# A change to a kernel

A Trainium2 kernel in raw Bass. Each change is traced through the code before it is run; then its result is given, and at the end why.

## The inputs

From the reference program:

~~~python
D_MODEL = 1024
BATCH = 1
SEQ = 512
DEPTH = 1
EPS = 1e-6
D_FF = 2816
N_MOD = 9
GLA_HEADS = 4
GLA_DK = D_MODEL // 2
GLA_DV = D_MODEL
GLA_HK = GLA_DK // GLA_HEADS
GLA_HV = GLA_DV // GLA_HEADS
GLA_RANK = 16
GLA_TAU = 16.0
GLA_CHUNK = 64
FOX_HEADS = 16
FOX_HD = D_MODEL // FOX_HEADS
FOX_W = FOX_HEADS * FOX_HD
Q_BLOCK = 128
SPLITS = (GLA_DK, GLA_DK, GLA_DV, GLA_RANK, GLA_DV, FOX_W, FOX_W, FOX_W, FOX_HEADS, D_MODEL, D_MODEL)
IN_COLS = 2 * GLA_DK + 2 * GLA_DV + GLA_RANK + 3 * FOX_W + FOX_HEADS + 2 * D_MODEL
NSA_HEADS = 8
NSA_GROUPS = 2
NSA_HPG = NSA_HEADS // NSA_GROUPS
NSA_DH = 64
CMP_STRIDE = 16
CMP_LEN = 2 * CMP_STRIDE
CMP_HIDDEN = 128
SEL_BLOCK = 64
SEL_TOPK = 16
WINDOW = 512
NSA_QBLOCK = 64
FORCE_BONUS = 1e4
RET_HEADS = 8
RET_DK = 64
RET_DV = 64
RET_CHUNK = 128
ROPE_BASE = 10000.0
NEG = -1e30
NSA_QW = NSA_HEADS * NSA_DH
NSA_KVW = NSA_GROUPS * NSA_DH
RET_QW = RET_HEADS * RET_DK
RET_VW = RET_HEADS * RET_DV
IN_W = sum(IN_WIDTHS)
def setup_inputs(seed=0):
    out = dict(first_inputs(seed))
    for name, value in second_inputs(seed + 1).items():
        if name != "x":
            out[name + "_2"] = value
    return out
def setup_inputs(seed=0):
    import zlib
    import numpy as np
    out = dict(_drawn_inputs(seed))
    spreads = {}
    factors = {'g_post': 2.71,
     'b_a': 4.386,
     'b_f': 56.464,
     'g_gla': 4.439,
     'ada_b_2': 4.115,
     'norm1_w_2': 6.657,
     'norm2_w_2': 5.734,
     'cmp_k_pe_2': 25.947,
     'cmp_v_pe_2': 38.864,
     'ret_norm_w_2': 27.466,
     'norm3_w_2': 23.212,
     'final_norm_w_2': 8.629}
    for name, (base, spread) in spreads.items():
        noise = np.random.default_rng([zlib.crc32(name.encode()), seed]).standard_normal(out[name].shape)
        drawn = base * np.exp(spread * noise) if base else spread * noise
        out[name] = __import__('jax').numpy.asarray(drawn.astype(out[name].dtype))
    for name, factor in factors.items():
        out[name] = (out[name] * factor).astype(out[name].dtype)
    return out
~~~

## The kernel

This version passes the check below. Parts that the changes do not touch are left out, as marked.

~~~python
from contextlib import ExitStack
import numpy as np
import concourse.bass as bass
from concourse import mybir
ALU = mybir.AluOpType
ACT = mybir.ActivationFunctionType
AX = mybir.AxisListType
F32 = mybir.dt.float32
F32R = mybir.dt.float32r
BF16 = mybir.dt.bfloat16
P = 128
D = 1024
T = 512
DF = 2816
KT = D // P
FT = DF // P
TT = T // P
# ... lines 18 to 22 left out
NC = T // 16 - 1
LEVELS = (128, 64, 32, 16, 8, 4, 2)
COLS = {}
def _cols(names):
    at = 0
# ... lines 28 to 37 left out
def plan(stages):
    out, c, m = [], 0, 0
    for kind, n in stages:
        out.append((kind, c, m, n))
        if kind == "ffn":
            c += FFN_SLABS
            m += 2 * FT + KT + 1
        elif kind == "mix1":
            c += 1 + 6 * HG + 4 * FP + 3 * KT + KT
            m += 1 + 6 * HG + 4 * FP + 3 * KT + KT
        elif kind == "mix2":
            c += 6 + 1 + 4 * NP + 4 * NP + 4 + KT + KT
            m += 6 + 1 + 4 * NP + 4 * NP + 4 + 2 * KT + KT
    return out, c
STAGES = [("ffn", 0), ("mix1", 0), ("ffn", 1), ("ffn", 2), ("mix2", 0), ("ffn", 3)]
LAST = len(STAGES)
def _counts(n):
    return [sum(n[:i]) for i in range(len(n))]
RING = 4
SPARE = 2
TWO = [False, True, True, True, False, False, False]
PLAIN = [0, 7, 6, 7, 7, 6, 7]
SPLIT = [KT - t if t else 0 for t in PLAIN]
EVENTS = _counts([1, 4, 4, 4, 2, 2, 2])
# ... lines 62 to 64 left out
class Chain:
    def __init__(self, engine, sem):
        self.engine, self.sem, self.base, self.k, self.per, self.i = engine, sem, 0, 0, 0, 0
    def link(self, instruction):
        instruction.then_inc(self.sem, 1)
        self.k += 1
        self.engine.wait_ge(self.sem, self.base + self.k + self.per * self.i)
    def enter(self, i, per):
        self.base, self.k, self.per, self.i = self.base + self.k, 0, per, i
    def leave(self, runs):
        assert self.k == self.per, f"{self.k} links in the body, {self.per} said"
        self.base, self.k, self.per, self.i = self.base + self.per * runs, 0, 0, 0
def spare_slabs():
# ... lines 78 to 83 stand in the diff
    return RING + SPARES.index(c) % SPARE if not n and c in SPARES else turn(c, n) % RING
# ... lines 85 to 92 stand in the diff
    return before
def build(nc, A, stages=STAGES, last=True):
    phases, n_slabs = plan(stages)
    ds = bass.ds
    with ExitStack() as ctx:
        def sem(name):
            return ctx.enter_context(nc.semaphore(name))
        cursor = [nc.sbuf_base + (-nc.sbuf_base) % 64]
        def sb(name, shape, dt=F32):
            size = int(np.prod(shape[1:])) * {BF16: 2}.get(dt, 4)
# ... lines 103 to 114 left out
        raw, wl = [], []
        wh = []
        def slab_buffers(s):
            at = cursor[0]
# ... lines 119 to 127 left out
        ones = sb("ones", [P, P])
# ... lines 129 to 161 left out
        lmask = sb("lmask", [P, len(LEVELS) + 1, P], mybir.dt.int32)
        segm = sb("segm", [P, T])
# ... lines 164 to 219 left out
        w1 = sb("w1", [P, 2, 16, P])
# ... lines 221 to 231 left out
        causal = sb("causal", [P, T])
        cmask = sb("cmask", [P, TT, NC])
        cvalid = sb("cvalid", [P, TT])
        loop_at = cursor[0]
        craw = sb("craw", [P, 2, T])
        cpe = sb("cpe", [P, 2, 32])
        cab = sb("cab", [P, 2, 2, T])
        chid = sb("chid", [P, 2, 2, NC])
        w2 = sb("w2", [P, 2, 64])
# ... lines 241 to 279 left out
        acc = [ctx.enter_context(nc.psum_tensor(f"bank{b}", [P, T], F32)) for b in range(2)]
        pair = ctx.enter_context(nc.psum_tensor("pair", [P, 2, T], F32))
        SC0, SC1 = pair[:, 0], pair[:, 1]
        ST, SC2, TP, OV = (ctx.enter_context(nc.psum_tensor(f"bank{b}", [P, T], F32)) for b in range(4, 8))
        SC = [SC0, SC1]
        TB = [TP, ST]
        HALF = T // 2
        def halves(h):
            return slice(HALF * h, HALF * (h + 1))
        def scratch(n):
            return (SC0, OV)[n % 2][:, 0:HALF]
        raw_in = [sem(f"raw_in{s}") for s in range(RING + SPARE)]
        hi_done, lo_done = sem("hi_done"), sem("lo_done")
# ... lines 293 to 304 left out
        sx_added = sem("sx_added")
        sx_done, s_sum, std_done = sem("sx_done"), sem("s_sum"), sem("std_done")
        rcol_done, rstd_done = sem("rcol_done"), sem("rstd_done")
        y_done, u_done, hh_done, h_done = sem("y_done"), sem("u_done"), sem("hh_done"), sem("h_done")
        x_done, post_ready = sem("x_done"), sem("post_ready")
        prodhi, prodlo = sem("prodhi"), sem("prodlo")
        out_ready = sem("out_ready")
        m1_in = sem("m1_in")
# ... lines 313 to 326 left out
        m2_in, n_pe, n_hid, n_act = sem("m2_in"), sem("n_pe"), sem("n_hid"), sem("n_act")
# ... lines 328 to 332 left out
        r_sq, r_var, r_std, r_g, r_hi, r_lo = (sem(f"r_{z}") for z in ("sq", "var", "std", "g", "hi", "lo"))
# ... lines 334 to 336 left out
        def lin(c, n=0, i=0):
            return c + n * i if n else c
        def stage_of(kind, n):
            return STAGES.index((kind, n))
        heads = {}
        for _, _, m, _ in phases:
            heads[m], heads[m + 1] = SC2, TP
        def bank(m):
            return heads.get(m, acc[m % 2])
        def tile_evacuated(eng, m, n=0, i=0):
            eng.wait_ge(acc_free[m % 2], lin(m // 2 + 1, n // 2, i))
        block = ctx.enter_context(nc.Block())
        @block.sync
        def _(sp):
            W = A["slabs"]
            for c in range(RING):
                sp.dma_start(raw[c][:], W[c]).then_inc(raw_in[c], 16)
            def fetch(c):
# ... lines 355 to 372 stand in the diff
                    sp.dma_start(A["out"][:, n, halves(h)], y[:, n, halves(h)]).then_inc(out_sent[0], 16)
            sp.wait_ge(out_sent[0], 16 * (KT + KT // 2))
        @block.gpsimd
# ... lines 376 to 386 stand in the diff
                            pool.wait_ge(sx_added, done + n - 1)
# ... lines 388 to 407 stand in the diff
            def high(c, n=0, i=0):
                if c >= n_slabs and not n:
                    return
                s = slot(c, n)
                act.wait_ge(raw_in[s], lin(landed(c, n), 16 * (n // RING), i))
                nc.scalar.activation(wh[s][:], raw[s][:], ACT.Copy).then_inc(hi_done, 1)
            def step(c, n=0, i=0, ahead=True):
                act.wait_ge(slab_done, lin(c + 1, n, i))
                if ahead:
                    high(c + RING - 1, n, i)
            def table(func):
                nc.scalar.activation(tick[0:1, 0:1], epsc[0:1, 0:1], func)
            def ada_load(e, n=0, i=0):
                if e >= 2:
                    act.wait_ge(ada_acc, lin(2 * (e - 1), 2 * n, i))
                piece = A["ada"][ds(lin(e + ADA0, n, i), 1)].rearrange("a p z k -> p (a z) k")
                act.dma_start(adaw[:, e % 2], piece).then_inc(ada_in[e % 2], 16)
            def std(ev, col, n=2, sums=None):
# ... lines 426 to 434 stand in the diff
            def out_tiles(b, c, m, per):
                nxt = c + KT * per
                table(ACT.Sqrt)
# ... lines 438 to 443 stand in the diff
                        src = acc[(m + t) % 2][:]
                    else:
                        tile_evacuated(act, m + t)
                        src = x[:, t]
                    nc.scalar.activation(sq[:, t % 2] if t else ssacc[:], src, ACT.Square).then_inc(sq_done, 1)
                    if TWO[b]:
# ... lines 450 to 457 stand in the diff
                    act.wait_ge(ssadd, SSADD[b] + 5)
                if not TWO[b]:
                    tile_evacuated(act, m + t0 + half)
                elif half:
                    act.wait_ge(slab_done, c)
                else:
                    act.wait_ge(half_done, b)
                for t in range(t0, KT):
                    src = bk[:, halves(t - t0)] if TWO[b] else x[:, t, hc]
                    nc.scalar.activation(sq[:, t % 2, hc], src, ACT.Square).then_inc(sqh_done, 1)
                if TWO[b]:
                    for t in range(t0, KT):
                        ins = nc.scalar.activation(y[:, t, hc], bk[:, halves(t - t0)], ACT.Identity, scale=post_g[:, t:t + 1])
                    ins.then_inc(acc_free[(m + t0 + half) % 2], 1)
            def new_squares(b, half, tiles=range(KT)):
                for n in tiles:
                    act.wait_ge(x_done, 16 * (b - 1) + 8 * half + n + 1)
                    nc.scalar.activation(y[:, n, halves(half)], x[:, n, halves(half)], ACT.Square).then_inc(sx_done, 1)
            def boundary(b, c, m, per, func):
                ev = EVENTS[b]
# ... lines 478 to 499 stand in the diff
                    split_h(b, 1)
                else:
                    out_halves(b, c, m, 1)
                    std(ev + 1, 2)
            def ffn(c, m, f):
                def unit(c, m, n, i, j, loads, z=0):
                    act.wait_ge(slab_done, lin(c + 1, n, i))
                    if n:
                        high(c + 3, n, i)
                    act.wait_ge(acc_free[(m + 1) % 2], lin((m + 1) // 2, n // 2, i))
                    nc.scalar.activation(sg[:], (acc[m % 2] if n else bank(m))[:], ACT.Silu).then_inc(acc_free[m % 2], 1)
                    if not n and z:
                        high(c + 3)
                    act.wait_ge(slab_done, lin(c + 2, n, i))
                    if n:
                        high(c + 4, n, i)
# ... lines 516 to 523 left out
                for first, end, _, work, load in ADA_RUNS[f]:
                    if first == end - 1:
                        for u in range(2):
                            j = 2 * first + u
                            unit(c + 2 * j, m + 2 * j, 0, 0, j, [e0 + j + 2] if load else [], first + u)
                    else:
                        with act.Fori(first, end) as i:
                            for u in range(2):
                                unit(c + 2 * u, m + 2 * u, 4, i, 2 * i + u, [e0 + u + 2] if load else [])
                b = stage_of("ffn", f) + 1
                out_tiles(b, c + 2 * FT, m + 2 * FT, 3)
                boundary(b, c + FFN_SLABS, m + 2 * FT, 3, ACT.Exp if f == 0 else ACT.Sigmoid if f == 2 else ACT.Silu)
            def leave(dst, m, func=ACT.Copy, **kw):
# ... lines 537 to 545 stand in the diff
                tile_evacuated(act, m)
                chain.link(nc.scalar.activation(nar2[32:48, :], nar[32:48, :], ACT.Identity,
                                                bias=cols[32:48, COLS["b_f"]:COLS["b_f"] + 1]))
                chain.link(nc.scalar.activation(nar[32:48, :], nar2[32:48, :], ACT.Abs))
                c, m = c + 1, m + 1
                gla_key(c, m, 0)
                for h in range(HG):
                    act.wait_ge(la_ready, h + 1)
                    b = COLS["b_a"] + h
                    nc.scalar.activation(lax[:, h], (SC0, SC1, OV, ST)[h][:], ACT.Identity, bias=cols[:, b:b + 1]).then_inc(la_x, 1)
# ... lines 556 to 566 left out
                for i in range(HG):
                    gla_head(c + 6 * i, m + 6 * i, i, i < HG - 1, () if i == 0 else (0, 1))
                    if i == 0:
                        act.wait_ge(la_done, 1)
                        act.dma_start(A["fneg_dram"], fneg16[32:48, :]).then_inc(f_stored, 16)
# ... lines 572 to 574 left out
                act.dma_start(tri[:], A["tri"]).then_inc(m1_in, 16)
# ... lines 576 to 585 left out
                act.dma_start(silu_c[:], A["cvec"].rearrange("(o b) d -> o b d", o=1).to_broadcast([P, 2, D])).then_inc(c_in, 16)
# ... lines 587 to 629 left out
            def gla_head(c, m, i, ahead, values=(0, 1)):
# ... lines 631 to 639 left out
                nc.scalar.activation(ac1[:], ST[:, 0:2 * P], ACT.Copy).then_inc(g_cross_out, 1)
# ... lines 641 to 672 left out
            def fox_pair(c, m, i, u, slabs):
# ... lines 674 to 690 left out
                    if n == 1 and slabs > 1:
                        act.dma_start(fneg[1 - u][:], forget_rows(i + 1)).then_inc(fneg_in, 16)
                for z in range(behind, slabs):
                    fox_step(c, m, (z + 3) % 4, i + (z > 0), u if z == 0 else 1 - u)
# ... lines 695 to 703 stand in the diff
                        nc.scalar.activation(dst, acc[(m + u) % 2][:], ACT.Copy).then_inc(n_kh, 1)
                    else:
                        leave(dst, m + u)
                step(c + 6)
                nc.scalar.activation(gt24[:], acc[(m + 6) % 2][0:24, :], ACT.Sigmoid).then_inc(acc_free[(m + 6) % 2], 1)
                for kv in range(2):
                    for g in range(2):
                        z = 2 * kv + g
                        act.wait_ge(n_hid, z + 1)
                        nc.scalar.activation(chid[:, kv, g], (SC0, SC1, SC2, TP)[z][:, 0:NC], ACT.Silu).then_inc(n_act, 1)
                act.wait_ge(n_cw, 1)
                nc.scalar.activation(kct[:, 0:NC], ST[:, 0:NC], ACT.Copy).then_inc(n_kc, 1)
# ... lines 716 to 725 left out
                for dst, name in ((rcos, "rcos"), (rsin, "rsin"), (rrot, "rrot"), (rblk, "rblk")):
                    act.dma_start(dst[:], A[name]).then_inc(r_in, 16)
# ... lines 728 to 747 left out
            def nsa_pair(c, m, i, slabs):
# ... lines 749 to 783 left out
                if slabs == 4:
                    act.wait_ge(slab_done, lin(c + 5, 4, i))
# ... lines 786 to 803 left out
            def ret_pair(c, m, i, last_pair):
                def among(z):
                    if not last_pair:
                        ret_step(c, m, z, i + 1)
                    else:
                        step(c + 4 + z, 4, i)
                        leave(sgb2[:, 4 + z], m + 4 + z, ACT.Sigmoid)
# ... lines 811 to 830 left out
            act.dma_start(cols[:], A["cols"]).then_inc(cols_in, 16)
            act.dma_start(silu_c[:, 0], A["cvec"][0:1].to_broadcast([P, D])).then_inc(c_in, 16)
            act.dma_start(ident[:], A["ident"]).then_inc(const_in, 16)
            act.dma_start(x[:], A["xt"]).then_inc(x_in, 16)
            act.dma_start(wa2[:], A["w_a2"]).then_inc(const_in, 16)
            for g in range(ADA0):
                act.dma_start(ada0[:, g], A["ada"][g]).then_inc(ada0_in[g], 16)
# ... lines 838 to 843 left out
            for n in range(KT):
                nc.scalar.activation(y[:, n], x[:, n], ACT.Square).then_inc(sx_done, 1)
# ... lines 846 to 854 left out
            for n in range(1, KT, 2):
                act.wait_ge(out_ready, KT + n + 1)
                act.dma_start(A["out"][:, n, halves(1)], y[:, n, halves(1)]).then_inc(out_sent[1], 16)
            act.wait_ge(out_sent[1], 16 * KT // 2)
        @block.vector
        def _(dve):
            V = nc.vector
            chain = Chain(dve, dve_chain)
            def modulation(rows, b, at):
                V.scalar_tensor_tensor(rows, rows, 1.0, silu_c[:, b], ALU.mult, ALU.mult,
                                       accum_out=mod[:].rearrange("p b j -> p (b j)")[:, ds(at, 1)])\
                    .then_inc(ada0_acc if isinstance(at, int) and at < 2 * ADA0 else ada_acc, 1)
            def ada_sum(e, b, n=0, i=0):
                s = e % 2
                dve.wait_ge(ada_in[s], lin(16 * (e // 2 + 1), 8 * n, i))
                for z in range(2):
                    modulation(adaw[:, s, z], b, lin(2 * (e + ADA0) + z, 2 * n, i))
            def ada_bias(b, first, n):
                at = COLS[("b_ada1", "b_ada2")[b]] + first
                part = mod[:, b, first:first + n]
                chain.link(V.tensor_tensor(part, part, cols[:, at:at + n], ALU.add))
            def recip(ev, col, n=2):
                dve.wait_ge(std_done, ev + 1)
                V.reciprocal(rcol[:, col:col + n], rcol[:, col:col + n]).then_inc(rcol_done, 1)
            def pre(p):
                b, v = PRE_MOD[p]
# ... lines 881 to 887 stand in the diff
                if TWO[p]:
                    dve.wait_ge(x_done, 16 * (p - 1) + 8 * half + 8)
                def u(n):
                    V.scalar_tensor_tensor(scratch(n), x[:, n, hc], pre_a[:, n:n + 1], rows[:, HALF:T], ALU.mult, ALU.mult)\
                        .then_inc(u_done, 1)
                for pair in range(0, KT, 2):
                    for n in (pair, pair + 1):
                        if pair:
                            dve.wait_ge(h_done, done + n - 1)
                        u(n)
                    for n in (pair, pair + 1):
# ... lines 899 to 904 stand in the diff
                for t in range(PLAIN[b] + half + 1):
                    tile_evacuated(dve, m + t)
                if half:
                    dve.wait_ge(h_done, 16 * b + 8)
                def scaled(n):
                    V.tensor_tensor(scratch(n), y[:, n, hc], rows[:, HALF:T], ALU.mult).then_inc(y_done, 1)
                for pair in range(0, KT, 2):
                    for n in (pair, pair + 1):
                        if pair:
                            dve.wait_ge(x_done, done + n - 1)
                        scaled(n)
                    for n in (pair, pair + 1):
                        dve.wait_ge(y_done, done + n + 1)
                        V.tensor_tensor(x[:, n, hc], x[:, n, hc], scratch(n), ALU.add).then_inc(x_done, 1)
            def set_post(b, v, half, gain, ready=False):
# ... lines 920 to 924 left out
                    last = V.tensor_scalar(post_g[:], gate, half, None, ALU.mult)
                if ready:
                    last.then_inc(post_ready, 1)
# ... lines 928 to 933 stand in the diff
                        V.scalar_tensor_tensor(x[:, t], acc[(m + t) % 2][:], post_g[:, t:t + 1], x[:, t], ALU.mult, ALU.add)\
                            .then_inc(acc_free[(m + t) % 2], 1)
                    if t < len(pieces):
# ... lines 937 to 942 left out
            def out_halves(b, c, m, half):
                t0, q = PLAIN[b], m + PLAIN[b] + half
                if half:
                    dve.wait_ge(slab_done, c)
                else:
                    dve.wait_ge(half_done, b)
                for t in range(t0, KT):
                    xt = x[:, t, halves(half)]
                    ins = V.scalar_tensor_tensor(xt, acc[q % 2][:, halves(t - t0)], post_g[:, t:t + 1], xt, ALU.mult, ALU.add)
# ... lines 952 to 966 stand in the diff
                    for half in range(2):
                        out_halves(b, c, m, half)
                        recip(ev + half, 2 * half)
                        if b < LAST:
                            norm_h(b, half, ev + half, (SC1, ST)[half])
                        else:
                            final(half, ev + half, (SC1, ST)[half])
            def final(half, ev, rows):
                dve.wait_ge(rstd_done, ev + 1)
                for n in range(KT):
                    V.scalar_tensor_tensor(y[:, n, halves(half)], x[:, n, halves(half)],
                                           cols[:, COLS["final"] + n:COLS["final"] + n + 1], rows[:, HALF:T],
                                           ALU.mult, ALU.mult).then_inc(out_ready, 1)
            def ffn(c, m, f):
                def unit(c, m, n, i, j, pieces, b):
                    for e in pieces:
                        ada_sum(e, b, n // 2, i)
                    dve.wait_ge(slab_done, lin(c + 2, n, i))
# ... lines 985 to 1012 left out
            def mix1(c, m, _):
                dve.wait_ge(m1_in, 32)
# ... lines 1015 to 1141 left out
            def fox_pair(m, i, u, ahead):
                dve.wait_ge(fneg_in, 16 * i + 16)
                dve.wait_ge(m1_in, 48)
# ... lines 1145 to 1168 left out
                    if ahead and n in (5, 7):
                        fox_low(m, n // 7, i + 1, 1 - u)
                dve.wait_ge(f_hi, i + 1)
                j = ds(i, 1)
# ... lines 1173 to 1181 stand in the diff
                    for g in range(2):
                        for half in range(2):
                            h = slice(64 * half, 64 * (half + 1))
                            src = craw[h, kv] if g == half else (OV, ST)[kv][h, :]
                            V.tensor_tensor(cab[h, kv, g, 0:16 * NC].rearrange("p (n l) -> p n l", l=16),
                                            src[:, 16 * half:16 * (NC + half)].rearrange("p (n l) -> p n l", l=16),
                                            cpe[h, kv:kv + 1, 16 * half:16 * half + 16].to_broadcast([64, NC, 16]), ALU.add)\
# ... lines 1189 to 1191 left out
                for z, dst in enumerate((vstok, vwtok)):
                    dve.wait_ge(n_vT, z + 1)
                    V.tensor_copy(dst[:], SC[z][:].rearrange("p (k q) -> p k q", q=P)).then_inc(n_vtok, 1)
# ... lines 1195 to 1324 left out
            for n in range(KT):
# ... lines 1326 to 1331 left out
                at = COLS["b_ada1"] + n
# ... lines 1333 to 1336 left out
                if n >= 2:
                    dve.wait_ge(h_done, 2 * n - 2)
                V.scalar_tensor_tensor((SC0, OV)[n % 2][:], x[:, n], pre_a[:, n:n + 1], SC1[:], ALU.mult, ALU.mult).then_inc(u_done, 2)
                dve.wait_ge(hh_done, 2 * n + 2)
                V.scalar_tensor_tensor(hl[:, n], (SC0, OV)[n % 2][:], mod[:, 0, n:n + 1], hh[:, n], ALU.add, ALU.subtract)\
                    .then_inc(h_done, 2)
            for kind, c, m, n in phases:
                {"ffn": ffn, "mix1": mix1, "mix2": mix2}[kind](c, m, n)
        @block.tensor
        def _(pe):
            MM = nc.tensor.matmul
            def bank_free(m, n=0, i=0):
                if m >= 2:
                    pe.wait_ge(acc_free[m % 2], lin(m // 2, n // 2, i))
# ... lines 1351 to 1357 stand in the diff
                    if fresh:
                        pe.wait_ge(fresh[0], fresh[1] + k + 1)
                    MM(out, wh[s][:, k], a, start=first and j == 0, stop=False)
                    MM(out, wh[s][:, k], b, start=False, stop=False)
                    ins = MM(out, wl[s][:, k], a, start=False, stop=end and j == len(tiles) - 1)
                if signal:
                    ins.then_inc(signal, 1)
            def of(h, l, at=0):
                return (lambda k: h[:, k + at]), (lambda k: l[:, k + at])
            def sum_out(b, half):
                t0 = HALF * half
                pe.wait_ge(ssadd, SSADD[b] + PLAIN[b] - 1)
                pe.wait_ge(sqh_done, HALVES[b] + SPLIT[b] * (half + 1))
                src = [ssacc] + [sq[:, (PLAIN[b] + z) % 2] for z in range(SPLIT[b])]
                for t in range(2):
                    for j, a in enumerate(src):
                        ins = MM(ST[:, 2 * half + t:2 * half + t + 1], a[:, t0 + P * t:t0 + P * (t + 1)], ones[:, 0:1],
# ... lines 1375 to 1385 stand in the diff
                for t in range(n):
                    ins = MM(rows[:, T - P * (n - t):T - P * (n - t - 1)], rcol[:, col + t:col + t + 1].to_broadcast([P, P]), ident[:],
                             start=True, stop=True)
                ins.then_inc(rstd_done, 1)
            def triple(out, s, k, a, b, start, stop):
                MM(out, wh[s][:, k], a, start=start, stop=False)
                MM(out, wh[s][:, k], b, start=False, stop=False)
                return MM(out, wl[s][:, k], a, start=False, stop=stop)
            def out_tiles(b, c, m, per, xh, xl, fresh):
                def parts(s):
                    return range(min(KT, FT - KT * s)) if per > 1 else range(KT)
                for t in range(PLAIN[b]):
                    bank_free(m + t)
                    for s in range(per):
                        slab(c + per * t + s, acc[(m + t) % 2][:], *of(xh, xl, KT * s), tiles=parts(s), first=s == 0, end=s == per - 1,
                             fresh=(fresh[0], fresh[1] + KT * s) if t == 0 else None)
                ev = EVENTS[b]
                for half in range(2):
                    hc, done, q = halves(half), 0, m + PLAIN[b] + half
                    bank_free(q)
                    for t in range(PLAIN[b], KT):
# ... lines 1407 to 1430 stand in the diff
            def head(p, c, m, after=None):
                banks = [bank(m), bank(m + 1), acc[m % 2], acc[(m + 1) % 2]]
                if p == 0:
                    for k in range(KT):
# ... lines 1435 to 1441 stand in the diff
                    return
                ev = EVENTS[p]
                for half in range(2):
                    hc = halves(half)
                    for k in range(KT):
# ... lines 1447 to 1459 stand in the diff
                            ins = triple(banks[s][:, hc], slot(c + s), k, hh[:, k, hc], hl[:, k, hc], k == 0, k == KT - 1)
                            if half == 0 and s == 3 and k == 4:
                                if TWO[p]:
                                    sum_new(p, 1)
                                else:
                                    spread(ev + 1, 2, ST)
# ... lines 1466 to 1469 left out
                        elif s == 2 and not TWO[p]:
                            sum_out(p, 1)
                    if half == 0 and TWO[p]:
                        spread(ev + 3, 6, ST)
# ... lines 1474 to 1480 left out
            def mix1(c, m, _):
# ... lines 1482 to 1513 left out
            def gla_head(c, m, i, ahead):
# ... lines 1515 to 1534 left out
                for l in range(len(LEVELS) + 1):
# ... lines 1536 to 1543 left out
                    if l == 3:
# ... lines 1545 to 1549 left out
                        MM(SC2[:, 3 * P:4 * P], kp[:, 2 * P:3 * P], qp[:, 3 * P:4 * P], start=True, stop=True).then_inc(g_cross, 1)
                        MM(ST[:, 0:2 * P], kp[:, P:2 * P], qc[:], start=True, stop=True).then_inc(g_cross, 1)
# ... lines 1552 to 1557 left out
                for e in range(2):
# ... lines 1559 to 1567 left out
                    MM(out[:, 3 * P:4 * P], v(3), adiag[:, 3], start=False, stop=True, skip_group_check=True).then_inc(g_o, 1)
# ... lines 1569 to 1571 left out
                MM(SC0[:], ones[:], osum[:], start=True, stop=True).then_inc(g_ss, 1)
# ... lines 1573 to 1622 left out
            def mix2(c, m, _):
# ... lines 1624 to 1634 left out
                pe.wait_ge(m2_in, 96)
# ... lines 1636 to 1746 left out
            def ret_pair(c, m, i, slabs):
# ... lines 1748 to 1751 left out
                for z in range(2):
                    tile_evacuated(pe, m + z, 4, i)
                    MM(SC[z][:], rrot[:], rqr[:, z], start=True, stop=True).then_inc(r_rot, 1)
# ... lines 1755 to 1764 left out
                for s in range(TT + 1):
# ... lines 1766 to 1775 left out
                    if s >= 1:
                        j = s - 1
                        for a in range(2):
                            h = slice(64 * a, 64 * (a + 1))
                            MM(OV[h, P * j:T], rvtok[:, j, h], rad[:, (2 * j + a) % 4, 0:T - P * j], start=j == 0, stop=j == TT - 1,
                               skip_group_check=True).then_inc(r_pv, 1)
                fill(3)
                pe.wait_ge(r_ro, i + 1)
                MM(SC2[:], rblk[:], ro[:], start=True, stop=True).then_inc(r_mean, 1)
                fill(4)
                pe.wait_ge(r_sq, i + 1)
                MM(TP[:], rblk[:], rsq[:], start=True, stop=True).then_inc(r_var, 1)
# ... lines 1788 to 1790 left out
            for n in range(KT):
                pe.wait_ge(sx_done, n + 1)
                for t in range(TT):
                    ins = MM(ST[:, 4 + t:5 + t], y[:, n, P * t:P * (t + 1)], ones[:, 0:1], start=t == 0 and n == 0, stop=n == KT - 1,
                             skip_group_check=True)
# ... lines 1796 to 1810 left out
def _tiles(w):
    rows, n = w.shape
# ... lines 1813 to 1818 left out
    both = np.stack([gu[:FT], gu[FT:]], 1).reshape(-1, P, KT, P)
    return [both, _tiles(w_dn)]
def _interleave(*lists):
    runs = len(lists[0][0]) // lists[0][1]
# ... lines 1823 to 1851 left out
def _ada_pieces(w, first=()):
    rows = w.T.reshape(9 * KT, P, D)
    rows = rows[list(first) + list(range(len(first), 9 * KT))]
    return rows.reshape(36, 2, P, D).transpose(0, 2, 1, 3)
def _constants():
# ... lines 1857 to 1866 left out
    end = (np.arange(NC) * 16 + 31)[None, None, :]
# ... lines 1868 to 1883 left out
def _layout(i):
# ... lines 1885 to 1905 left out
    w1 = np.stack([i["cmp_k_w1_2"][0], i["cmp_v_w1_2"][0]]).reshape(2, 2, 16, 64, P)
# ... lines 1907 to 1925 left out
~~~

## The check

Each version is built for the chip and then run in the instruction-level simulator with its race detector on. The run must end, and the outputs must be finite and agree with the reference within bounds. A version can fail by a data race, a semaphore race, a deadlock, NaN or inf, wrong values, a read of memory that it has not written, or a refusal by the build. The simulator fills memory that was never written with NaN and refuses most reads of bytes that still belong to an earlier tile.

## Change 1, to the kernel above

~~~diff
--- before.py
+++ after.py
@@ -78,6 +78,14 @@
     heads = [c for _, c, _, _ in plan(STAGES)[0][1:]]
     return [c + 1 + z for c in heads for z in range(SPARE)]
 SPARES = spare_slabs()
+EARLY = {c: 2 if kind.startswith("mix") else 6 for (_, c, _, _), (kind, _, _, _) in zip(plan(STAGES)[0][1:], plan(STAGES)[0])}
+def order(c):
+    for head, early in EARLY.items():
+        if head - early <= c <= head:
+            return c + SPARE
+        if head < c <= head + SPARE:
+            return c - 1 - early
+    return c
 def turn(c, n=0):
     return c - sum(x < c + n for x in SPARES)
 def slot(c, n=0):
@@ -85,8 +93,6 @@
 def landed(c, n=0):
     return 16 * ((SPARES.index(c) // SPARE if not n and c in SPARES else turn(c, n) // RING) + 1)
 def freed_by(c):
-    if c in SPARES:
-        return freed_by(c - 1 - SPARES.index(c) % SPARE)
     k, before = turn(c), c
     while turn(before) > k - RING or before in SPARES:
         before -= 1
@@ -355,18 +361,33 @@
                 sp.wait_ge(slab_done, freed_by(c) + 1)
                 sp.dma_start(raw[slot(c)][:], W[c]).then_inc(raw_in[slot(c)], 16)
             at = RING
-            for _, first, _, _ in phases[1:] + [("end", n_slabs, 0, 0)]:
-                runs = (first - at) // RING
+            for kind, first, _, _ in phases[1:] + [("end", n_slabs, 0, 0)]:
+                early = first - EARLY.get(first, 0)
+                runs = (early - at) // RING
                 with sp.Fori(0, runs) as i:
                     for s in range(RING):
                         c = at + s
                         sp.wait_ge(slab_done, c - RING + 1 + RING * i)
                         sp.dma_start(raw[slot(c)][:], W[ds(c + RING * i, 1)].rearrange("a p k n -> p (a k) n"))\
                           .then_inc(raw_in[slot(c)], 16)
-                at += RING * runs
-                while at < min(first + 8, n_slabs):
-                    fetch(at)
-                    at += 1
+                for c in range(at + RING * runs, early):
+                    fetch(c)
+                if first == n_slabs:
+                    break
+                for z in range(SPARE):
+                    c = first + 1 + z
+                    sp.dma_start(raw[slot(c)][:], W[c]).then_inc(raw_in[slot(c)], 16)
+                for c in [*range(early, first + 1), *range(first + 1 + SPARE, first + 6)]:
+                    fetch(c)
+                if kind == "mix1":
+                    for dst, name in ((lmask, "lmask"), (segm, "segm")):
+                        sp.dma_start(dst[:], A[name]).then_inc(m1_in, 16)
+                if kind == "mix2":
+                    for dst, name in ((w1, "w1"), (w2, "w2"), (cpe, "cpe"), (causal, "causal"), (cmask, "cmask"), (cvalid, "cvalid")):
+                        sp.dma_start(dst[:], A[name]).then_inc(m2_in, 16)
+                for c in range(first + 6, first + 8):
+                    fetch(c)
+                at = first + 8
             for h in range(2):
                 for n in range(0, KT, 1 + h):
                     sp.wait_ge(out_ready, KT * h + n + 1)
@@ -376,11 +397,11 @@
         def _(pool):
             def low(c, n=0, i=0):
                 s = slot(c)
-                pool.wait_ge(hi_done, lin(c + 1, n, i))
+                pool.wait_ge(hi_done, lin(order(c) + 1, n, i))
                 nc.gpsimd.tensor_tensor(wl[s][:], raw[s][:], wh[s][:], ALU.subtract).then_inc(lo_done, 1)
             def sum_squares(b, half):
-                hc, done = halves(half), 14 * (b - 1) + 7 * half
-                for n in range(KT):
+                hc, done = halves(half), 8 * (b - 1) + 4 * half
+                for n in range(KT - 3):
                     pool.wait_ge(sx_done, 8 + 16 * (b - 1) + 8 * half + n + 1)
                     if n:
                         if n > 1:
@@ -388,20 +409,23 @@
                         nc.gpsimd.tensor_tensor(y[:, n, hc], y[:, n, hc], y[:, n - 1, hc], ALU.add).then_inc(sx_added, 1)
             at = 0
             for b, (_, first, _, _) in enumerate(phases[1:] + [("end", n_slabs, 0, 0)], 1):
-                runs = (first - at) // RING
+                early = first - EARLY.get(first, 0)
+                runs = (early - at) // RING
                 with pool.Fori(0, runs) as i:
                     for s in range(RING):
                         low(at + s, RING, i)
-                for c in range(at + RING * runs, min(first + 3, n_slabs)):
+                for c in range(at + RING * runs, early):
                     low(c)
-                at = first + 3
+                if first == n_slabs:
+                    break
+                for c in [*range(first + 1, first + 1 + SPARE), *range(early, first + 1)]:
+                    low(c)
                 if TWO[b]:
                     sum_squares(b, 0)
-                if at < n_slabs:
-                    low(at)
-                    at += 1
+                low(first + 1 + SPARE)
                 if TWO[b]:
                     sum_squares(b, 1)
+                at = first + 2 + SPARE
         @block.scalar
         def _(act):
             chain = Chain(act, act_chain)
@@ -426,9 +450,9 @@
                 act.wait_ge(s_sum, ev + 1)
                 nc.scalar.activation(rcol[:, col:col + n], (sums or ST)[:, col:col + n], ACT.Sqrt, scale=1.0 / D, bias=epsc[:, 0:1])\
                     .then_inc(std_done, 1)
-            def split_h(p, half):
+            def split_h(p, half, tiles=range(KT)):
                 b, v = PRE_MOD[p]
-                for n in range(KT):
+                for n in tiles:
                     act.wait_ge(u_done, 16 * p + 8 * half + n + 1)
                     nc.scalar.activation(hh[:, n, halves(half)], scratch(n), ACT.Identity,
                                          bias=mod[:, b, 24 * v + n:24 * v + n + 1]).then_inc(hh_done, 1)
@@ -438,6 +462,9 @@
                 for t in range(PLAIN[b]):
                     for s in range(per):
                         step(c + per * t + s)
+                        if c + per * t + s + RING == nxt - EARLY.get(nxt, 0):
+                            for z in range(SPARE):
+                                high(nxt + 1 + z)
                     if t >= 3:
                         act.wait_ge(ssadd, SSADD[b] + t - 2)
                     if TWO[b]:
@@ -450,8 +477,8 @@
                         if t == 0:
                             act.wait_ge(post_ready, b)
                         nc.scalar.activation(y[:, t], src, ACT.Identity, scale=post_g[:, t:t + 1]).then_inc(acc_free[(m + t) % 2], 1)
-                for z in range(per == 1, 3):
-                    high(nxt + z)
+                if per > 1:
+                    high(nxt)
             def out_halves(b, c, m, half):
                 hc, t0, bk = halves(half), PLAIN[b], acc[(m + PLAIN[b] + half) % 2]
                 if half == 0:
@@ -478,22 +505,26 @@
                 out_halves(b, c, m, 0)
                 std(ev, 0)
                 if TWO[b]:
-                    now = 5 if per > 1 else 4
+                    now = KT if per > 1 else 5
                     new_squares(b, 0, range(now))
-                    out_halves(b, c, m, 1)
-                    new_squares(b, 0, range(now, KT - 1))
-                    std(ev + 1, 2)
-                    new_squares(b, 0, range(KT - 1, KT))
-                    std(ev + 2, 4, sums=SC1)
+                    if per == 1:
+                        out_halves(b, c, m, 1)
+                        new_squares(b, 0, range(now, KT))
+                    std(ev + 1, 4, sums=SC1)
+                    if per > 1:
+                        out_halves(b, c, m, 1)
+                    split_h(b, 0, range(0, 3))
+                    std(ev + 2, 2)
+                    split_h(b, 0, range(3, 5))
                     high(c + 3)
-                    split_h(b, 0)
+                    split_h(b, 0, range(5, KT))
                     new_squares(b, 1)
                     std(ev + 3, 6)
                     table(func)
                     split_h(b, 1)
                 elif b < LAST:
+                    split_h(b, 0)
                     high(c + 3)
-                    split_h(b, 0)
                     out_halves(b, c, m, 1)
                     std(ev + 1, 2)
                     table(func)
@@ -537,9 +568,6 @@
                 nc.scalar.activation(dst, bank(m)[:], func, **kw).then_inc(acc_free[m % 2], 1)
             def mix1(c, m, _):
                 act.wait_ge(slab_done, c)
-                act.wait_ge(h_done, 16 * 2)
-                for dst, name in ((lmask, "lmask"), (segm, "segm")):
-                    act.dma_start(dst[:], A[name]).then_inc(m1_in, 16)
                 step(c, ahead=False)
                 nc.scalar.activation(nar[:], bank(m)[0:48, :], ACT.Copy).then_inc(acc_free[m % 2], 1)
                 high(c + 4)
@@ -695,9 +723,6 @@
                 act.wait_ge(f_o, i + 1)
                 nc.scalar.activation(obh[:, ds(i, 1)].rearrange("p a t -> p (a t)"), OV[:], ACT.Copy).then_inc(f_hi, 1)
             def mix2(c, m, _):
-                act.wait_ge(h_done, 16 * 5)
-                for dst, name in ((w1, "w1"), (w2, "w2"), (cpe, "cpe"), (causal, "causal"), (cmask, "cmask"), (cvalid, "cvalid")):
-                    act.dma_start(dst[:], A[name]).then_inc(m2_in, 16)
                 for u, dst in enumerate((craw[:, 0], craw[:, 1], ksh[:], vst[:, 0], kwh[:], vst[:, 1])):
                     step(c + u, ahead=u > 0)
                     if u in (2, 4):
@@ -881,7 +906,7 @@
                 gain = cols[:, PRE_GAIN[p]:PRE_GAIN[p] + KT]
                 ada_bias(b, 24 * v, 16)
                 chain.link(V.scalar_tensor_tensor(pre_a[:], mod[:, b, 24 * v + 8:24 * v + 16], 1.0, gain, ALU.add, ALU.mult))
-            def norm_h(p, half, ev, rows):
+            def norm_h(p, half, ev, rows, among=None):
                 b, v = PRE_MOD[p]
                 hc, done = halves(half), 16 * p + 8 * half
                 dve.wait_ge(rstd_done, ev + 1)
@@ -899,6 +924,8 @@
                         dve.wait_ge(hh_done, done + n + 1)
                         V.scalar_tensor_tensor(hl[:, n, hc], scratch(n), mod[:, b, 24 * v + n:24 * v + n + 1], hh[:, n, hc],
                                                ALU.add, ALU.subtract).then_inc(h_done, 1)
+                    if among and pair == 2:
+                        among()
             def post(b, m, half, ev, rows):
                 hc, done = halves(half), 16 * (b - 1) + 8 * half
                 dve.wait_ge(rstd_done, ev + 1)
@@ -928,6 +955,8 @@
                 else:
                     chain.link(last)
             def out_tiles(b, c, m, per, pieces=()):
+                if b < LAST:
+                    pre(b)
                 for t in range(PLAIN[b]):
                     if not TWO[b]:
                         dve.wait_ge(slab_done, c + per * (t + 1))
@@ -952,15 +981,12 @@
                 ins.then_inc(acc_free[q % 2], 1)
             def boundary(b, c, m, per):
                 ev = EVENTS[b]
-                if b < LAST:
-                    pre(b)
                 if TWO[b]:
                     recip(ev, 0)
                     post(b, m, 0, ev, SC1)
-                    recip(ev + 1, 2)
-                    recip(ev + 2, 4)
-                    norm_h(b, 0, ev + 2, SC1)
-                    post(b, m, 1, ev + 1, ST)
+                    recip(ev + 1, 4)
+                    norm_h(b, 0, ev + 1, SC1, lambda: recip(ev + 2, 2))
+                    post(b, m, 1, ev + 2, ST)
                     recip(ev + 3, 6)
                     norm_h(b, 1, ev + 3, ST)
                 else:
@@ -1173,9 +1199,9 @@
                 V.tensor_tensor(obl[:, j].rearrange("p a t -> p (a t)"), OV[:], obh[:, j].rearrange("p a t -> p (a t)"),
                                 ALU.subtract).then_inc(f_lo, 1)
             def mix2(c, m, _):
-                dve.wait_ge(m2_in, 96)
                 dve.wait_ge(n_kh, 1)
                 V.tensor_tensor(ksl[:], bank(m + 2)[:], ksh[:], ALU.subtract).then_inc(acc_free[m % 2], 1)
+                dve.wait_ge(m2_in, 96)
                 for kv in range(2):
                     tile_evacuated(dve, m + kv)
                     dve.wait_ge(n_swap, kv + 1)
@@ -1351,7 +1377,7 @@
             def slab(c, out, xh, xl, n=0, i=0, tiles=range(KT), first=True, end=True, signal=slab_done, wait=True,
                      fresh=None):
                 if wait:
-                    pe.wait_ge(lo_done, lin(c + 1, n, i))
+                    pe.wait_ge(lo_done, lin(order(c) + 1, n, i))
                 s = slot(c, n)
                 for j, k in enumerate(tiles):
                     a, b = xh(k), xl(k)
@@ -1375,11 +1401,13 @@
                                  start=t == 0 and j == 0, stop=j == len(src) - 1, skip_group_check=True)
                 ins.then_inc(s_sum, 1)
             def sum_new(b, half):
-                t0 = HALF * half
-                pe.wait_ge(sx_added, 14 * (b - 1) + 7 * (half + 1))
-                for t in range(2):
-                    ins = MM((SC1, ST)[half][:, 4 + 2 * half + t:5 + 2 * half + t], y[:, KT - 1, t0 + P * t:t0 + P * (t + 1)], ones[:, 0:1],
-                             start=t == 0, stop=True, skip_group_check=True)
+                t0, src = HALF * half, range(KT - 4, KT)
+                pe.wait_ge(sx_added, 8 * (b - 1) + 4 * (half + 1))
+                for n in src:
+                    pe.wait_ge(sx_done, 8 + 16 * (b - 1) + 8 * half + n + 1)
+                    for t in range(2):
+                        ins = MM((SC1, ST)[half][:, 4 + 2 * half + t:5 + 2 * half + t], y[:, n, t0 + P * t:t0 + P * (t + 1)], ones[:, 0:1],
+                                 start=t == 0 and n == src[0], stop=n == src[-1], skip_group_check=True)
                 ins.then_inc(s_sum, 1)
             def spread(ev, col, rows, n=2):
                 pe.wait_ge(rcol_done, ev + 1)
@@ -1407,24 +1435,22 @@
                         for s in range(per):
                             cc = c + per * t + s
                             if half == 0:
-                                pe.wait_ge(lo_done, cc + 1)
+                                pe.wait_ge(lo_done, order(cc) + 1)
                             for k in parts(s):
                                 ins = triple(acc[q % 2][:, halves(t - PLAIN[b])], slot(cc), k, xh[:, KT * s + k, hc],
                                              xl[:, KT * s + k, hc], s == 0 and k == 0, s == per - 1 and k == parts(s)[-1])
                                 done += 1
                                 if half and k == parts(s)[-1]:
                                     ins.then_inc(slab_done, 1)
-                                if half and done == 2:
+                                if half and done == (2 if TWO[b] else 6):
                                     sum_out(b, 0)
-                                if half and done == 5:
+                                if half and done == (4 if TWO[b] else 9):
                                     spread(ev, 0, SC1)
                     if half == 0:
                         ins.then_inc(half_done, 1)
                 if TWO[b]:
-                    sum_out(b, 1)
-                    spread(ev + 1, 2, ST)
                     sum_new(b, 0)
-                    spread(ev + 2, 4, SC1)
+                    spread(ev + 1, 4, SC1)
                 elif b == LAST:
                     sum_out(b, 1)
                     spread(ev + 1, 2, ST)
@@ -1435,7 +1461,7 @@
                         pe.wait_ge(h_done, 2 * k + 2)
                         for s in range(RING):
                             if k == 0:
-                                pe.wait_ge(lo_done, c + s + 1)
+                                pe.wait_ge(lo_done, order(c + s) + 1)
                             ins = triple(banks[s][:], slot(c + s), k, hh[:, k], hl[:, k], k == 0, k == KT - 1)
                             if k == KT - 1:
                                 ins.then_inc(slab_done, 1)
@@ -1447,13 +1473,17 @@
                         pe.wait_ge(h_done, 16 * p + 8 * half + k + 1)
                         for s in range(2):
                             if k == 0 and half == 0:
-                                pe.wait_ge(lo_done, c + s + 1)
+                                pe.wait_ge(lo_done, order(c + s) + 1)
                             ins = triple(banks[s][:, hc], slot(c + s), k, hh[:, k, hc], hl[:, k, hc], k == 0, k == KT - 1)
                             if k == KT - 1 and half:
                                 ins.then_inc(slab_done, 1)
+                        if half == 0 and TWO[p] and k == 1:
+                            sum_out(p, 1)
+                        if half == 0 and TWO[p] and k == 5:
+                            spread(ev + 2, 2, ST)
                     for s in range(2, RING):
                         if half == 0:
-                            pe.wait_ge(lo_done, c + s + 1)
+                            pe.wait_ge(lo_done, order(c + s) + 1)
                             if (m + s) // 2 - 1:
                                 pe.wait_ge(acc_free[(m + s) % 2], (m + s) // 2 - 1)
                         for k in range(KT):
~~~

### Trace

1. Hunks in the diff's order.
- `EARLY`, `order`: spares move ahead of the last 2 or 6 slabs of the previous stage in the `hi_done`/`lo_done` count.
- `freed_by`: the spare branch goes.
- Sync loop: spare fetches into `raw[4]`, `raw[5]` are issued after slab `early-1`, with no wait of their own; the `lmask`, `segm` (`m1_in`) and `w1`…`cvalid` (`m2_in`) loads move to this queue.
- Pool: `low` waits on `order(c)+1`; `sum_squares` covers 5 tiles (4 adds on `sx_added`); loop reordered.
- ACT `split_h` takes `tiles`; `out_tiles` copies spares early; `boundary` swaps events ev+1 and ev+2; `high(c+3)` moves.
- ACT `mix1`, `mix2`: the loads and their `h_done` waits (32, 80) go.
- DVE: `among` hook; `pre(b)` moves into `out_tiles`; event order; the `m2_in` wait moves below the `ksl` line.
- PE: `order` on every `lo_done` wait; `sum_new` sums `y[:,4..7]`; `sum_out(p,1)` and `spread(ev+2,2,ST)` move into `head`.

2. Do the three engines agree on the slab order? Take head H after an ffn (early 6, per 3, nxt = c+24). Pool runs H+1, H+2, H-6…H, H+3; `order` gives them H-6, H-5, H-4…H+2, H+3, contiguous. ACT fires the spares when `c+per*t+s+4 == nxt-6`, at slab c+14 = H-10 (t=4, s=2), right after `step` did high(H-7). Later steps give H-6 onward; with PLAIN 7 the last step is H-4, doing high(H-1), then `high(nxt)`. After a mix (early 2, per 1, PLAIN 6): trigger at t=2 (slab H-6, high(H-3)), then t=3..5 do H-2, H-1, H. For b=6, `EARLY.get` is 0 and `high` returns past `n_slabs`. All three sequences match.

3. Is the unwaited spare DMA ordered after the last readers of `raw[4]`, `raw[5]`? The previous fetch, slab early-1, waits on `slab_done` ≥ about H-10, well past the previous head's spares, whose PE use implied `lo_done`. The sync queue issues the spare only after that wait. `landed` gives `16*(index//2+1)`, one DMA per semaphore per stage. ACT's write of `wh[4]` follows `step`'s `slab_done` wait. Closed.

4. Can the sync fetches block ACT? `high(H+3)` needs fetch(H+3): turn(H+3) = turn(H)+1, so `freed_by` is H-3 and the wait is `slab_done ≥ H-2`. fetch(H+4), (H+5), (H+6) wait for H-1, H, H+1. These come from PE's second half of `out_tiles` and the head, and none needs a later sync instruction. No cycle there.

5. What guards the moved mix loads now? They follow fetch(first+5). turn(H+5) = k+3, so `freed_by` is H-1 and the wait is `slab_done ≥ H`: PE has finished the last down-projection matmul of the ffn before. The removed guards were `h_done ≥ 32` and `h_done ≥ 80`: 16 counts per norm, so the end of `norm_h` for p=1 and p=4. The new wait is earlier. It covers PE's reads up to slab H-1 and whatever those waited on (the DVE units through `fresh`). It does not cover the boundary work on `y`, `sq`, `ssacc`, `x`, `hh`, `hl`, `post_g`, `pre_a`. Whether `lmask`, `segm`, `w1` and the rest share bytes with those depends on lines 103 to 231, which are left out. The printed lines show no shared address.

6. Semaphore counts for these loads. `m1_in`: DVE waits 32, then 48 in `fox_pair`; `tri` adds the third 16 from ACT late in `mix1`. Formerly ACT issued all three; now `tri` is ordered after the first wait through ACT's wait on `la_done`, produced by DVE after its `wait_ge(m1_in, 32)`, provided line 575 sits after the i=0 trip, which it does. `m2_in` 96 is the full six. The `ksl` line reads `bank(m+2)` and `ksh` only, behind `n_kh`, so moving the wait below it is harmless, and `cpe` is read after it.

7. Event order for TWO stages, b=1, ev=1. PE raises `s_sum` as sum_out(0), sum_new(0), sum_out(1), sum_new(1); ACT `std` columns are 0, 4 (SC1), 2, 6; DVE `recip` and PE `spread` use the same 0, 4, 2, 6. `SSADD`, `HALVES` are untouched. `sx_added`: 4 adds per half, 8 per boundary; for b=1, half 0, PE waits 4, half 1 waits 8, b=2 waits 12. Pool's n=2 waits `done+1`. `y[:,4]` holds tiles 0..4 and PE adds 5, 6, 7 behind `sx_done`. Counts agree.

8. Deadlock in the reordered boundary? PE: sum_new(0), spread(ev+1), head k=0 (`h_done` 17), k=1 (18), sum_out(1), k=2…5, spread(ev+2). ACT for per>1: `out_halves(b,1)` comes after std(ev+1) and waits `slab_done ≥ c`, already met; `split_h(0..2)` needs u 0, 1, 2. DVE u(2) needs `h_done` 17, from hh0. Then sum_out(1) gets `sqh_done`, std(ev+2) runs, split 3. DVE in pair 2 waits hh3, which follows std(ev+2); `among` then runs recip(ev+2), met. spread(ev+2) proceeds. Pool: sum_squares(0) needs `sx_done` from squares issued before; low(H+3) follows `high(c+3)` between split 4 and 5, needed by PE at s=3 only. Chain resolves.

9. PSUM accesses in new places. sum_new(0) writes SC1 columns 4, 5 with start; it waits `sx_done` for tile 7, after `x_done`, after every `scaled(n)` read of SC1. sum_out(1) writes ST after ACT's std(ev) read of ST: ordered through spread(ev)'s `rcol_done` wait. spread(ev+2) writes ST after std(ev+2), via recip. sum_new(1) and ACT's std(ev+3) on ST follow post(1) through `sx_done`. `post(1)` reuses SC0/OV behind `h_done ≥ 16b+8`. sum_new's group opens with start on t=0, n=4 only; the Trainium skill, "PSUM — Partial Sum Buffer", states that this clears the bank's bits, so column 5 is overwritten first and then accumulates.

10. `acc` for head s=2, 3: the wait is `(m+s)//2-1`, for s=3 the release of the second-half bank. For per>1 ACT's `out_halves(b,1)` now comes later but still before split 0, so it is released in time; the wait orders it regardless.

11. `sq` and `y` in `out_halves(b,1)`: it writes `y[:, t, half 1]`, disjoint from half 0 squares. sum_out(1) reads `sq` and `ssacc` later; their next writers in `out_tiles` are a stage away.

12. `pre(b)` moved earlier: `pre_a` was last read by DVE in the previous `norm_h`, long before, with waits between. `ada_bias` needs the `mod` entries complete. `out_tiles` takes `pieces`, handled inside the loop after `pre(b)`; which `mod` columns they fill rests on left-out lines. The bias write to `mod[24v:24v+16]` touches columns other than those ACT reads for the previous norm.

13. Weighing. Counts, event order and PSUM ordering close on printed lines. Two places stay open on unseen lines: the mix loads guarded by `slab_done ≥ H` in place of `h_done`, which would race if they overlay boundary buffers, and the earlier `pre(b)`. The riskiest access is the `lmask`/`w1` load, guarded on the printed code by fetch(first+5)'s `sp.wait_ge(slab_done, freed_by(c) + 1)`. The forecast is a pass, with a data race as the likeliest alternative.

Verdict before the run: it passes the check (chance of passing: 57 in 100).

### Result

The version failed with a data race.

~~~text
PsumBankConflict: PSUM bank conflict (core 0): PE WRITE(pair) and the earlier DVE READ(pair) both use PSUM bank 3, partitions 0-31, and nothing orders them: the earlier instruction is DVE instruction #169 and engine PE is only synchronized with DVE instructions through #166.
Prior Instruction I-3790 : DVE TensorTensor wait:S[x_done]>=6 out=[dt.float32@bank7_set:[[512, 128], [1, 256]]] in=[dt.float32@y_52_set+3584:[[4096, 128], [1, 256]], dt.float32@pair_set+768:[[1024, 128], [1, 256]]] op=AluOpType.mult  update:S[y_done]++1
Current Instruction I-7485 :  PE Matmult wait:S[sx_done]>=13 out=[dt.float32@pair_set+516:[[1024, 128], [1, 1]]] in=[dt.float32@ones_68_set:[[128, 128], [1, 1]], dt.float32@y_52_set+2048:[[4096, 128], [1, 128]]] start_tensor_calc=True stop_tensor_calc=False tile_size=(128, 128) tile_position=(0, 0) 
~~~

## Trying a fix

Step 9 let the first write of `sum_new` wait for tile 7, which the code does not. The PE matmul waits `sx_done>=13` = 8 + 0 + 0 + 4 + 1, so b=1, half 0, n=4, and it writes `pair`+516, column 4 of `SC1`. The DVE read is `scaled(7)`: `y`+3584 is tile 7, `x_done>=6` is its `done + n - 1`, and `pair`+768 is `rows[:, HALF:T]` in `SC1`. Square 4 needs only the fifth `x_done`, so tiles 5 to 7 may still read the bank. The change's per-tile wait opened this; the old `sx_added` count of 7 implied every square. The repair must put tile 7's square before the first matmul. Half 1 has the same slip on `ST`, and one wait ahead of the loop mends both.

~~~diff
--- before.py
+++ after.py
@@ -1404,6 +1404,6 @@
                 t0, src = HALF * half, range(KT - 4, KT)
                 pe.wait_ge(sx_added, 8 * (b - 1) + 4 * (half + 1))
+                pe.wait_ge(sx_done, 8 + 16 * (b - 1) + 8 * half + KT)
                 for n in src:
-                    pe.wait_ge(sx_done, 8 + 16 * (b - 1) + 8 * half + n + 1)
                     for t in range(2):
                         ins = MM((SC1, ST)[half][:, 4 + 2 * half + t:5 + 2 * half + t], y[:, n, t0 + P * t:t0 + P * (t + 1)], ones[:, 0:1],
~~~

The eighth square waits for the eighth `x_done`, which DVE posts after `y_done` of `scaled(7)`, so every read of `SC1` or `ST` precedes the first matmul. No new deadlock appears: the old loop ended on the same count before `s_sum`, and ACT issues those squares without needing that sum. The four-tile sum stays. What remains is a fault hidden behind this one, in the earlier mix loads or `pre(b)`, whose buffers rest on left-out lines. Chance of passing: 74 in 100.

The patched version passed the check.

The pass confirms that one wait for the eighth square orders the `SC1` write, though it was not run on a chip. The same line covers `ST` in half 1, which no run tested alone. The patch cures the fault and gives up the overlap of tiles 4 to 6 with later squares. "so tiles 5 to 7 may still read the bank" is false for tile 5: `scaled(5)` stands before the add of tile 4. "The repair must put tile 7's square before the first matmul" asks for more than the fault needs: while the sum stays in this bank, what must come first is the read of `scaled(7)`, which stands before the add of tile 6. The unseen mix loads brought no failure.

## Why change 1 failed

The deciding rule comes from the Trainium skill, "PSUM — Partial Sum Buffer": two engines on one bank and quadrant collide whatever the addresses, with error 1004 and mostly wrong reads. Disjoint columns are no defence, and a chip is harmed whenever the two overlap in time. The kernel before the change wrote this bank behind seven adds, the last of which needs the square of tile 7.

The trace in hindsight. Step 9 took the last wait of the loop as the guard for all eight matmuls. The printed wait sits inside `for n in src`, with `src = range(KT - 4, KT)`. Running the first trip against the pair loop of `post` leaves `scaled(6)` and `scaled(7)` unordered. Step 7 counted `sx_added` falling to 4 per half without asking what the old 7 had ordered.

Step 9's "sum_new(1) and ACT's std(ev+3) on ST follow post(1) through `sx_done`" fails in the same way for the first matmuls of `sum_new(1)`; the message does not report that pair, and the patched line covers it too. Step 13 carried the error on when it said that PSUM ordering closes on printed lines. Its two open places, the mix loads and the earlier `pre(b)`, stand unchanged in the patched version.

To carry over. When one wait for a whole result is split into per-tile waits inside a matmul loop, check the first matmul's wait value against the last access of every other engine to the output's PSUM bank and quadrant, disjoint columns included.
